# A change to a kernel

A Trainium2 kernel in raw Bass. Each change is traced through the code before it is run; then its result is given, and at the end why.

## The inputs

From the reference program:

~~~python
D_MODEL = 1024
BATCH = 1
SEQ = 512
DEPTH = 2
DEC_BATCH = 8
DEC_SEQ = 4
PAST_LEN = 4096
PAGE_SIZE = 128
MIX_WIDTH = D_MODEL
H_GLA = 4
DV_GLA = (MIX_WIDTH // 2) // H_GLA
DK_GLA = DV_GLA // 2
GATE_RANK = 16
GATE_TEMP = 16.0
H_RET = 4
DK_RET = (MIX_WIDTH // 2) // H_RET
DV_RET = DK_RET
D_FF = ((8 * D_MODEL // 3 + 127) // 128) * 128
CHUNK = 64
ROPE_BASE = 10000.0
EPS = 1e-6
PROJ_SIZES = (H_GLA * DK_GLA, H_GLA * DK_GLA, H_GLA * DV_GLA, H_GLA * DV_GLA, GATE_RANK,
              H_RET * DK_RET, H_RET * DK_RET, H_RET * DV_RET, H_RET * DV_RET)
PROJ_COLS = sum(PROJ_SIZES)
kernel_name = "hymba_gla_retnet_macaron_step"
_drawn_inputs = setup_inputs
def setup_inputs(seed: int = 0) -> dict:
    key = jax.random.key(seed)
    ks = jax.random.split(key, 16)
    f = jnp.float32
    nrm = lambda k, shape, s: jax.random.normal(k, shape, f) * s
    return {
        "x_prompt": nrm(ks[0], (BATCH, SEQ, D_MODEL), 1.0),
        "x_sample": nrm(ks[1], (DEC_BATCH, DEC_SEQ, D_MODEL), 1.0),
        "state_gla": nrm(ks[2], (DEPTH, DEC_BATCH, H_GLA, DK_GLA, DV_GLA), 2.0),
        "state_ret": nrm(ks[3], (DEPTH, DEC_BATCH, H_RET, DK_RET, DV_RET), 2.0),
        "norm_g": 1.0 + nrm(ks[4], (DEPTH, 6, D_MODEL), 0.05),
        "w1_gu": nrm(ks[5], (DEPTH, D_MODEL, 2 * D_FF), D_MODEL ** -0.5),
        "w1_down": nrm(ks[6], (DEPTH, D_FF, D_MODEL), D_FF ** -0.5),
        "w2_gu": nrm(ks[7], (DEPTH, D_MODEL, 2 * D_FF), D_MODEL ** -0.5),
        "w2_down": nrm(ks[8], (DEPTH, D_FF, D_MODEL), D_FF ** -0.5),
        "w_in": nrm(ks[9], (DEPTH, D_MODEL, PROJ_COLS), D_MODEL ** -0.5),
        "w_a2": nrm(ks[10], (DEPTH, GATE_RANK, H_GLA * DK_GLA), GATE_RANK ** -0.5),
        "b_a": nrm(ks[11], (DEPTH, H_GLA * DK_GLA), 0.1),
        "gn_gla": 1.0 + nrm(ks[12], (DEPTH, H_GLA * DV_GLA), 0.05),
        "gn_ret": 1.0 + nrm(ks[13], (DEPTH, H_RET * DV_RET), 0.05),
        "w_out": nrm(ks[14], (DEPTH, MIX_WIDTH, D_MODEL), MIX_WIDTH ** -0.5),
    }
def setup_inputs(seed=0):
    import zlib
    import numpy as np
    out = dict(_drawn_inputs(seed))
    spreads = {}
    factors = {}
    for name, (base, spread) in spreads.items():
        noise = np.random.default_rng([zlib.crc32(name.encode()), seed]).standard_normal(out[name].shape)
        drawn = base * np.exp(spread * noise) if base else spread * noise
        out[name] = __import__('jax').numpy.asarray(drawn.astype(out[name].dtype))
    for name, factor in factors.items():
        out[name] = (out[name] * factor).astype(out[name].dtype)
    return out
~~~

## The kernel

This version passes the check below. Parts that the changes do not touch are left out, as marked.

~~~python
from contextlib import ExitStack
import concourse.bass as bass
from concourse import mybir
F32 = mybir.dt.float32
F32R = mybir.dt.float32r
U8 = mybir.dt.uint8
ALU = mybir.AluOpType
ACT = mybir.ActivationFunctionType
AX = mybir.AxisListType
P = 128
EPS = 1e-6
LN_EXP = "natural_log_exp_and_others"
GATE_TEMP = 16.0
SPLIT_SLOTS = 4
UNITS = 4
UNIT_KT = 8
CH = 128
LEVELS = (64, 32, 16, 8, 4, 2, 1)
PLAIN_GROUPS = 3
TERM_INPUTS = (4, 5, 6, 0, 1, 2, 3)
C_ORDER = ("c11", "u2", "u3", "u4_c22", "c12", "c21")
class Signal:
    def __init__(self, sem, per_layer):
        self.sem, self.per = sem, per_layer
    def at(self, l, i):
        return l * self.per + (i + 1)
def const_layout(HR, T, TS, NS):
    cols, at = {}, 0
# ... lines 29 to 31 left out
        cols[name] = (at, at + n)
        at += n
    return cols, at
def trunk_kernel(nc, x_prompt, x_sample, state_gla, state_ret, norm_g, w1_gu, w1_down, w2_gu, w2_down,
                 w_in, w_a2, b_a, gn_gla, gn_ret, w_out, consts, masks,
                 y_prompt, y_sample, gla_p, ret_p, gla_s, ret_s, gammas):
    DEPTH, NS, HG, DKG, DV = state_gla.shape
    HR, DKR = state_ret.shape[2:4]
    TP, D = x_prompt.shape[1:]
    DS = x_sample.shape[1]
    TS = NS * DS
    T = TP + TS
    HALF = T // 2
    TA = 2 * CH
    TOK = (slice(0, TA), slice(TA, T))
    KD = D // P
    KP = KD // 2
    FF = w1_down.shape[1]
    KF = FF // P
    GR = w_a2.shape[1]
    NCH = TP // CH
    HA = HG + HR
    QT = HG * DKG // P
# ... lines 55 to 60 stand in the diff
    V_GLA = DEPTH * NN * KD
    V_RET = V_GLA + DEPTH * HG
    V_BA = V_RET + DEPTH * HR
# ... lines 64 to 74 left out
    DOWN_GROUPS, OUT_GROUPS = KD, KD // UNITS
    UP = (0, PLAIN_GROUPS + DOWN_GROUPS + len(IN_GROUPS) + OUT_GROUPS)
    DOWN = (UP[0] + PLAIN_GROUPS, UP[1] + PLAIN_GROUPS)
    WIN = DOWN[0] + DOWN_GROUPS
    WOUT = WIN + len(IN_GROUPS)
    GROUPS = DOWN[1] + DOWN_GROUPS
    NL = len(LEVELS)
    TILE0 = 2 * PLAIN_GROUPS
    NPAIR = KF - TILE0
    TH = T // 2
    KH = KD // 2
    NTERM = len(TERM_INPUTS)
    FIRST_HIGH = 4
    LATE = (NTERM - FIRST_HIGH) * KH
# ... lines 89 to 103 left out
    S = NCH
# ... lines 105 to 112 left out
    STATS_AT, SUMS_AT = (2, 2, 4), 3
# ... lines 114 to 119 left out
    with ExitStack() as ctx:
        def sb(name, shape, dt=F32):
            return ctx.enter_context(nc.sbuf_tensor(name, shape, dt))
        def sem(name):
            return ctx.enter_context(nc.semaphore(name))
        def sig(name, per_layer):
            return Signal(sem(name), per_layer)
        def overlay(*tensors):
            out = []
            with ExitStack() as place:
                for name, shape, dt in tensors:
                    out.append(place.enter_context(nc.sbuf_tensor(name, shape, dt)))
            return out
        x = sb("x", [P, KD, T])
        raw = sb("raw", [P, UNITS, UNIT_KT, P])
        w_hi = sb("w_hi", [P, SPLIT_SLOTS, UNIT_KT // 2, P], F32R)
        w_lo = sb("w_lo", [P, SPLIT_SLOTS, UNIT_KT // 2, P], F32R)
# ... lines 137 to 144 stand in the diff
        sq = sb("sq", [P, 2, T])
        tmp = sb("tmp", [P, 2, T])
# ... lines 147 to 152 stand in the diff
        xs_hi, xs_lo = overlay(("xs_hi", [P, KD, T], F32R), ("xs_lo", [P, KD, T], F32R))
        y, = overlay(("y", [P, KD, T], F32))
        _, held = overlay(("ahead_of_held", [P, KD * T], F32), ("held", [P, HELD, 2, P], F32R))
        ret_state, gla_state, v_gla_s, v_split, k_split = overlay(
            ("ret_state", [P, HR, NS, DV], F32), ("gla_state", [P, QT, NS, DV], F32),
            ("v_gla_s", [TS, HG, P], F32), ("v_split", [P, HA, P], F32R),
            ("k_split", [P, HR * P + QT * P], F32R))
# ... lines 160 to 165 stand in the diff
        _, t_2 = overlay(("ahead_of_t_2", [P, (LATE + TILE0) * T], F32), ("t_2", [P, KH, TH], F32))
        _, xn = overlay(("ahead_of_xn", [P, (KF + 9) * T], F32), ("xn", [P, 4, KH, TH], F32))
        _, first_t1 = overlay(("ahead_of_first_t1", [P, (KF + 17) * T], F32), ("first_t1", [P, 2, KH, TH], F32R))
        _, first_t3_hi = overlay(("ahead_of_first_t3", [P, (KF - 2) * T], F32), ("first_t3_hi", [P, KH, TH], F32R))
        _, first_t3_lo = overlay(("ahead_of_first_t3_lo", [P, (KF + 9) * T], F32), ("first_t3_lo", [P, KH, TH], F32R))
# ... lines 171 to 192 left out
        _, y_out, o_lo, o_hi = overlay(("ahead_of_v_t", [P, 7 * QT * T + QT * HALF], F32), ("y_out", [P, KD, T], F32),
                                       ("o_lo", [P, HA, T], F32R), ("o_hi", [P, HA, T], F32R))
        assert KD == HA == 2 * HR
        _, x_sq = overlay(("ahead_of_g_t", [P, (7 * QT + HA) * T + QT * HALF], F32), ("x_sq", [P, KD, T], F32))
        _, q_lvl = overlay(("ahead_of_g_t2", [P, (7 * QT + HA) * T + QT * HALF], F32), ("q_lvl", [P, QT, HALF], F32))
        _, w_third = overlay(("ahead_of_a_gla", [P, (7 * QT + 2 * HA + 2 * HR) * T + QT * HALF], F32),
                             ("w_third", [P, UNIT_KT, 2, P], F32R))
        _, w_fourth = overlay(("ahead_of_fourth", [P, 7 * QT * T + QT * HALF - 2 * UNIT_KT * P], F32),
# ... lines 201 to 207 left out
        ps = ctx.enter_context(nc.psum_tensor("ps", [P, 8, 512], F32))
        ps_row = ps.rearrange("p b c -> p (b c)")
        def pair(i):
            at = 2 * i * 512 + 512 - TA
# ... lines 212 to 217 stand in the diff
        def c(name, parts=P):
            a, b = cc[name]
# ... lines 220 to 225 stand in the diff
        cos, sin = c("cos"), c("sin")
        def gain(l, n, k):
            return vecs[:, bass.ds(l * (NN * KD) + (n * KD + k), 1)]
        def post_gain(l, q, k):
            return vecs[:, bass.ds(l * (NN * KD) + ((2 * q + 1) * KD + k), 1)]
# ... lines 231 to 234 left out
        raw_ready = [sem(f"raw_ready{i}") for i in range(UNITS)]
# ... lines 236 to 238 left out
        split_used = [sem(f"split_used{i}") for i in range(SPLIT_SLOTS)]
# ... lines 240 to 248 left out
        Y_AT = (0, KD + 1, 2 * KD + 3)
        y_sq, y_read = sig("y_sq", 3 * KD + 4), sig("y_read", 3 * KD + 4)
# ... lines 251 to 258 left out
        pair_loaded = [sem(f"pair_loaded{u}") for u in range(UNITS)]
        sum_ready, term_high, term_done = sig("sum_ready", 2 * NPAIR * 4), sig("term_high", 2 * NPAIR * NTERM), sig("term_done", 2 * NPAIR * NTERM)
        outer_ready, inner_ready = sig("outer_ready", 2 * (3 * NPAIR - 1)), sig("inner_ready", 2 * (4 * NPAIR + 1))
        t1_moved, t3_moved = sig("t1_moved", 2 * 2), sig("t3_moved", 2 * 2)
        kept_ready, c_ready = sig("kept_ready", 2 * NPAIR), sig("c_ready", 2 * NPAIR * len(C_ORDER))
# ... lines 264 to 269 stand in the diff
        swapped, rot_parts, rotated = sig("swapped", 2 * HR), sig("rot_parts", 2 * HR), sig("rotated", 2 * HR)
        silu_done = sig("silu_done", HA)
# ... lines 272 to 297 left out
        def wait(eng, signal, l, i):
            eng.wait_ge(signal.sem, signal.at(l, i))
        def split_slot(u, half):
            return 2 * (u % 2) + half
        def half_units(kt):
            return (0, 0, (kt + 1) // 2), (1, (kt + 1) // 2, kt // 2)
        UNIT_ORDER = tuple((u, half) for u in range(UNITS) for half in range(2))
        PAIR_ORDER = ((0, 0), (1, 0), (0, 1), (1, 1)) + UNIT_ORDER[4:]
        def wait_unit(eng, g, u):
            eng.wait_ge(split_used[split_slot(u, 1)], 2 * g + (u // 2 + 2))
# ... lines 308 to 322 left out
        def wait_done(eng, l, f, n, j):
            wait(eng, term_done, l, (f * NPAIR + n) * NTERM + j)
# ... lines 325 to 331 left out
        def wait_c(eng, l, f, n, which):
            wait(eng, c_ready, l, (f * NPAIR + n) * len(C_ORDER) + C_ORDER.index(which))
        def wait_slot(eng, l, f, n, j):
            if n:
                wait_done(eng, l, f, n - 1, j)
            elif j < SPLIT_SLOTS:
                eng.wait_ge(split_used[j], 2 * plain_end(l, f) + 1)
            elif (l, f) != (0, 0):
                wait_done(eng, l, f - 1, NPAIR - 1, j)
# ... lines 341 to 351 left out
        def xb_part(c_, part, n):
            if c_ == 0 and n < T1_MOVE + 1 + part:
                return first_t1[:, part]
# ... lines 355 to 360 stand in the diff
            wait_unit(eng, l * GROUPS + (WIN + (t - 1) // UNITS), (t - 1) % UNITS)
        def y_buf(q):
            return y_out if q == 1 else y
        held_ends = [sum(DOWN_KT[:u + 1]) * 2 * P for u in HELD_UNITS]
        needs = [min(n for n, end in enumerate(held_ends) if end >= min((k + 1) * T, held_ends[-1])) for k in range(KD)]
# ... lines 366 to 373 left out
        def weight_place(u, half, k0, n, keep, own=None):
            if own is not None:
                return own[:, k0:k0 + n, 0, :], own[:, k0:k0 + n, 1, :]
            if keep:
                at = sum(DOWN_KT[:u]) + k0
# ... lines 379 to 390 left out
        def _(sp):
            sp.dma_start(cst[:, :], consts[:, 0:TAB0]).then_inc(loaded, 16)
            for c_ in range(NCH // 2):
                sp.dma_start(x_tok[:, c_, :], x_prompt[0, c_ * P:(c_ + 1) * P, :]).then_inc(x_loaded[c_], 16)
            def unit(g, u, rows, kt):
                sp.wait_ge(split_ready[split_slot(u, 1)], 2 * g + (u // 2 + 1))
                sp.sem_inc(units_issued, 1)
                sp.dma_start(raw[:, u, 0:kt, :], rows.rearrange("(k p) m -> p k m", p=P)).then_inc(raw_ready[u], 16)
            def k_parts(g, w, l, cols, kts):
                k0 = 0
                for u in range(UNITS):
                    unit(g, u, w[l, k0 * P:(k0 + kts[u]) * P, cols], kts[u])
                    k0 += kts[u]
            def load_next(l, f, n, e, w_gu, w_down):
                u = 2 * (n % 2) + e
                if n < 2:
                    sp.wait_ge(split_ready[split_slot(u, 1)], 2 * plain_end(l, f) + (u // 2 + 1))
                elif e == 0:
                    wait_sum(sp, l, f, n - 2, SUM_ORDER[min(n - 2, 2)][3])
                    wait_term(sp, l, f, n - 2, 1)
                else:
                    wait_term(sp, l, f, n - 2, 6)
                if n < NPAIR:
                    col = (TILE0 + n) * P + e * FF
# ... lines 415 to 423 stand in the diff
                sp.dma_start(h_away[2 * l + f, :, t - AWAY0, :], low_away[:, :].bitcast(F32)).then_inc(sent_away, 16)
            def fetch(l, f, part):
                wait_done(sp, l, f, NPAIR - 1, part)
                t0, t1 = AWAY0 + part * KH, min(AWAY0 + (part + 1) * KH, AWAY1)
# ... lines 428 to 433 stand in the diff
                        unit(l * GROUPS + UP[f] + i, u, w_gu[l, :, bass.ds(i * (2 * P) + (u // 2 * P + u % 2 * FF), P)], KD)
                for n in range(2):
                    for e in range(2):
                        load_next(l, f, n, e, w_gu, w_down)
                load_next(l, f, 2, 0, w_gu, w_down)
                for n in range(NPAIR):
                    load_next(l, f, n + 2, 1, w_gu, w_down)
                    if AWAY0 <= TILE0 + n - 1 < AWAY1:
# ... lines 442 to 456 stand in the diff
                    for u in range(UNITS):
                        unit(l * GROUPS + (WIN + j), u, w_in[l, :, col + u * P:col + (u + 1) * P], KD)
                for j in range(OUT_GROUPS):
                    for u in range(UNITS):
                        unit(l * GROUPS + (WOUT + j), u, w_out[l, :, j * (UNITS * P) + u * P:j * (UNITS * P) + (u + 1) * P], KD)
                    if j == 0:
                        sp.wait_ge(in_read.sem, l * NIN + NIN)
# ... lines 464 to 471 left out
            sp.wait_ge(y_copied, 4)
            sp.dma_start(y_rows[:, 0:2, :], y_tok[:, 0:2, :]).then_inc(stored, 16)
            sp.wait_ge(y_copied, 6)
            sp.dma_start(y_rows[:, 2:4, 0:W], y_tok[:, 2:4, 0:W]).then_inc(stored, 16)
            sp.wait_ge(y_copied_dve, 2)
            sp.dma_start(y_rows[:, 2:4, W:2 * W], y_tok[:, 2:4, W:2 * W]).then_inc(stored, 16)
# ... lines 478 to 482 left out
        def _(pool):
# ... lines 484 to 486 left out
            def group(g, kts, order=UNIT_ORDER, keep=(), own={}):
                for i, (u, half) in enumerate(order):
                    _, k0, n = half_units(kts[u])[half]
                    hi, lo = weight_place(u, half, k0, n, u in keep, own.get(u))
                    pool.wait_ge(hi_split, g * (2 * UNITS) + (i + 1))
                    pool.tensor_tensor(lo, raw[:, u, k0:k0 + n, :], hi.bitcast(F32), ALU.subtract)\
                        .then_inc(split_ready[split_slot(u, half)], 1)
# ... lines 494 to 499 left out
            def mask_queries(l):
# ... lines 501 to 507 left out
                for n, src, dst in ((QT, q_dec, q_gla_s), (HR, q_r, q_ret_s)):
                    for b0, nb in ((0, NS - 1), (NS - 1, 1)):
                        t0, at, step_ = TP + b0 * DS, b0 * (TS + DS), (TS + DS if nb > 1 else DS)
# ... lines 511 to 520 left out
            for l in range(DEPTH):
                for f in range(2):
# ... lines 523 to 525 left out
                    for n, j in POOL_LOWS:
                        if j == 6 and n + 1 < NPAIR:
                            wait_sum(pool, l, f, n + 1, 1)
                        elif j == 6:
                            wait(pool, h_ready, l, f * KF + TILE0 + n - 1)
# ... lines 531 to 538 stand in the diff
                        pool.tensor_tensor(a_w[:, :, GR:2 * GR], a_raw[:, :, :], a_w[:, :, 0:GR].bitcast(F32),
                                           ALU.subtract).then_inc(a_split.sem, 1)
                        group(l * GROUPS + WIN, FULL_KT, own=THIRD_OWN)
                        with pool.Fori(1, len(IN_GROUPS)) as i:
                            group(l * GROUPS + WIN + i, FULL_KT)
# ... lines 544 to 548 left out
        def _(pe):
            for s in range(SPLIT_SLOTS):
                pe.sem_inc(split_used[s], 1)
            def wait_split(g, u, half):
                pe.wait_ge(split_ready[split_slot(u, half)], 2 * g + (u // 2 + 3))
# ... lines 554 to 559 left out
            def unit(g, u, kt, hi, lo, k0, bank, first, last, before_k=None, halves=(0, 1), turn=0):
                for half, h0, n in half_units(kt):
                    if half not in halves:
                        continue
                    s = split_slot(u, half)
                    wait_split(g, u, half)
                    for k in range(n):
                        if before_k:
                            before_k(k0 + h0 + k)
                        mm = products(w_hi[:, s, k, :], w_lo[:, s, k, :], hi, lo, k0 + h0 + k, bank, first and h0 + k == 0,
                                      last and h0 + k == kt - 1, turn=turn)
                    mm.then_inc(split_used[s], 1)
# ... lines 572 to 650 left out
            def ffn(l, f):
                g0 = l * GROUPS + UP[f]
# ... lines 653 to 657 left out
                unit(g0, 3, KD, xs_hi, xs_lo, 0, 6, True, True,
                     before_k=lambda k: pre_stats(l, 2 * f) if k == SUMS_AT else None)
                for i in range(1, PLAIN_GROUPS):
                    for par in range(2):
                        wait(pe, up_scaled, l, f * TILE0 + 2 * i + par - 2)
# ... lines 663 to 665 left out
                wait_c(pe, l, f, NPAIR - 1, "u4_c22")
                def wait_h(k):
                    if not AWAY0 <= k < AWAY1:
                        wait(pe, h_ready, l, f * KF + k)
                    elif (k - AWAY0) % KH == 0:
                        pe.wait_ge(fetched[(k - AWAY0) // KH], 16 * (2 * l + f + 1))
                def down_tile(m, par, before_k=None):
                    k0 = 0
                    for u in range(UNITS):
# ... lines 675 to 690 stand in the diff
                for a, order in ((0, (0, 1, 2, 3)), (1, (3, 0, 1, 2))):
                    for u in order:
                        for half, h0, n in half_units(DOWN_KT[u]):
                            s = split_slot(u, half)
# ... lines 695 to 697 left out
                            for k in range(n):
                                kx = starts[u] + h0 + k
                                mm = products(wh[:, k, :], wl[:, k, :], h_hi, h_lo, kx, 2, u == order[0] and h0 + k == 0,
                                              u == order[-1] and h0 + k == DOWN_KT[u] - 1, parts=(a,), turn=LATE)
                                if k == n - 1 and a == (0 if u in HELD_UNITS else 1):
                                    mm.then_inc(split_used[s], 1)
# ... lines 704 to 742 left out
            def level_scores(l, n):
# ... lines 744 to 749 left out
                for c_ in range(NCH):
                    for hh in range(QT):
                        at = (c_ * QT + hh) * (CH // 2)
# ... lines 753 to 1046 left out
        def _(act):
# ... lines 1048 to 1060 left out
            def split_high(g, u, kts, halves_of=(0, 1), keep=False, own=None):
                for half in halves_of:
                    if half == 0:
                        act.wait_ge(raw_ready[u], g * 16 + 16)
                    _, k0, n = half_units(kts[u])[half]
                    if not keep and own is None:
                        act.wait_ge(split_used[split_slot(u, half)], 2 * g + (u // 2 + 1))
                    hi, _ = weight_place(u, half, k0, n, keep, own)
                    act.activation(hi, raw[:, u, k0:k0 + n, :], ACT.Copy).then_inc(hi_split, 1)
# ... lines 1070 to 1124 left out
            def xb_split(l, f, c_):
                if c_ in (4, 5):
                    wait(act, xn_ready, l, f * KD + (KH - 1 if c_ == 4 else KD - 1))
                else:
                    if c_ != 2:
                        wait(act, t_ready, l, f * 4 + {6: 2, 0: 1, 1: 3, 3: 4}[c_] - 1)
                    if c_ in (2, 3):
                        act.wait_ge(split_used[SPLIT_SLOTS - 1], 2 * plain_end(l, f) + 1)
                act.activation(xb_part(c_, 0, 0), xb_source(c_), ACT.Copy).then_inc(xb_high.sem, 1)
            def move_part(l, f, n):
                if n in (T3_MOVE, T3_MOVE + 1):
                    act.wait_ge(xb_ready.sem, xb_ready.at(l, f * NTERM + 4))
                    act.activation(xb[:, 1, n - T3_MOVE], xb_part(1, n - T3_MOVE, 0), ACT.Copy).then_inc(t3_moved.sem, 1)
                elif n in (T1_MOVE, T1_MOVE + 1):
                    act.wait_ge(xb_ready.sem, xb_ready.at(l, f * NTERM + 3))
                    act.activation(xb[:, 0, n - T1_MOVE], xb_part(0, n - T1_MOVE, 0), ACT.Copy).then_inc(t1_moved.sem, 1)
            def keep(l, f, n):
# ... lines 1142 to 1146 left out
                act.activation(kept, ps[:, 0, 0:TH], ACT.Copy).then_inc(kept_ready.sem, 1)
            def silu_pair(l, f, n):
                wait_c(act, l, f, n, "c12")
                act.activation(tmp[:, 0, :], tmp[:, 0, :], ACT.Silu).then_inc(pair_silu.sem, 1)
            def pair_high(l, f, n):
                wait(act, h_made, l, f * NPAIR + n)
# ... lines 1153 to 1159 stand in the diff
                    term_split(l, f, n, 6)
                    pair_high(l, f, n - 1)
# ... lines 1162 to 1177 left out
            def up(l, f):
# ... lines 1179 to 1196 left out
                    term_split(l, f, 0, j)
                for n in range(NPAIR):
# ... lines 1199 to 1205 stand in the diff
                g = first_group(l + q // 2, (q + 1) % 3)
                for u, half in units:
                    split_high(g, u, FULL_KT, (half,))
            def split_before(l, q, g0, m):
# ... lines 1210 to 1214 left out
            def split_behind(l, q, g0, m):
                if q != 1:
                    split_high(g0 + m + 1, 1, DOWN_KT, (1,), keep=(m + 2 == KD))
                    split_high(g0 + m + 1, 2, DOWN_KT, keep=(m + 2 == KD))
                    split_high(g0 + m + 1, 3, DOWN_KT)
                elif m + 2 < KD - 1:
                    split_high(g0 + (m + 2) // UNITS, (m + 2) % UNITS, FULL_KT, own=w_third if m + 2 == KD - 2 else None)
# ... lines 1222 to 1242 stand in the diff
                        after_tile(l, m)
                if q == 1:
                    first_units(l, q, UNIT_ORDER[0:2])
                    wait(act, out_part_done, l, 0)
                    evict(l, q, KD - 2, TOK[0])
# ... lines 1248 to 1266 left out
                last = q == 2 and l == DEPTH - 1
# ... lines 1268 to 1446 left out
        def _(dve):
# ... lines 1448 to 1616 left out
            def up(l, f):
# ... lines 1618 to 1650 left out
                for n in range(NPAIR):
                    pair_window(l, f, n)
# ... lines 1653 to 1658 stand in the diff
                wait(dve, y_sq, l, Y_AT[q] + m)
                if m > 1:
                    wait(dve, acc_step, l, q * (KD - 2) + m - 2)
                cols = TOK[0] if q == 1 and m == KD - 2 else slice(0, T)
                dve.tensor_tensor(acc[:, cols], sq[:, 0, :] if m == 1 else acc[:, cols], sq[:, m % 2, cols], ALU.add)\
                   .then_inc(acc_step.sem, 1)
            def residual(l, q, pre=None):
# ... lines 1666 to 1668 left out
                for a in range(2):
# ... lines 1670 to 1675 left out
                    def add_y(j):
                        wait(dve, y_scaled, l, (2 * q + a) * KP + j)
                        xj = x[:, 2 * j:2 * j + 2, TOK[a]]
                        dve.tensor_tensor(xj, xj, y_buf(q)[:, 2 * j:2 * j + 2, TOK[a]], ALU.add).then_inc(x_ready.sem, 1)
# ... lines 1680 to 1706 left out
            def rotate(l, n):
                buf, scale = (q_r, 1.0) if n < HR else (k_r, DKR ** -0.5)
# ... lines 1709 to 1909 left out
            def update_sample_state(l, i):
# ... lines 1911 to 1913 left out
                if h < HG:
                    rows, q = slice(h % 2 * DKG, (h % 2 + 1) * DKG), h // 2
# ... lines 1916 to 1961 left out
                    o = dve.tensor_copy(cst[i * TS:(i + 1) * TS, cc[name][0]:cc[name][1]], c(name, TS))
            o.then_inc(tables_spread, 1)
# ... lines 1964 to 1971 stand in the diff
                        wait(dve, pre_ready, l, 1)
                        dve.wait_ge(tables_loaded, 16 * l + 16)
# ... lines 1974 to 2045 left out
                for m in range(KD):
                    add_squares(l, 1, m)
                    for i in DELTAS_BEHIND.get(m, ()) if m > 1 else ():
                        update_sample_state(l, i)
                        if i + 2 < HA:
# ... lines 2051 to 2058 stand in the diff
                dve.tensor_copy(y_tok[:, c_, W:2 * W], ps[:, 2 * c_ + 1, :]).then_inc(y_copied_dve, 1)
            dve.wait_ge(y_turned, 5)
            dve.tensor_copy(y_tok[0:TS, NCH, W:2 * W], ps[0:TS, 2, :]).then_inc(y_copied_dve, 1)
# ... lines 2062 to 2065 left out
def _tables(np, HR, DKR, TP, NS, DS):
    TS = NS * DS
    T = TP + TS
    cols, n = const_layout(HR, T, TS, NS)
# ... lines 2070 to 2075 left out
    half = DKR // 2
# ... lines 2077 to 2103 left out
    return tab, np.concatenate(parts, 1).astype(np.float32), [float(g) for g in gam]
def kernel(**inputs):
# ... lines 2106 to 2112 left out
    DEPTH, NS, HG, DKG, DV = given["state_gla"].shape
    HR, DKR = given["state_ret"].shape[2:4]
    B, TP, D = given["x_prompt"].shape
    DS = given["x_sample"].shape[1]
# ... lines 2117 to 2127 left out
~~~

## The check

Each version is built for the chip and then run in the instruction-level simulator with its race detector on. The run must end, and the outputs must be finite and agree with the reference within bounds. A version can fail by a data race, a semaphore race, a deadlock, NaN or inf, wrong values, a read of memory that it has not written, or a refusal by the build. The simulator fills memory that was never written with NaN and refuses most reads of bytes that still belong to an earlier tile.

## Change 1, to the kernel above

~~~diff
--- before.py
+++ after.py
@@ -55,6 +55,13 @@
     NN = norm_g.shape[1]
     DOWN_KT = [(KF + UNITS - 1 - u) // UNITS for u in range(UNITS)]
     FULL_KT = [KD] * UNITS
+    KPAIRS, ROW_PAIRS = 3, 3
+    BK = 2 * KPAIRS
+    BLOCK_KT = [(KF - BK) // UNITS] * UNITS
+    BLOCK_ROWS = 2 * ROW_PAIRS
+    DOWN_ORDER, DOWN_HIGHS = (0, 2, 3, 1, 5, 4, 6), (0, 1, 3, 2, 4, 5, 6)
+    DOWN_BANK, DOWN_SUM_BANK = {0: 4, 2: 5, 4: 6, 3: 7}, {1: 4, 2: 5, 3: 6, 4: 7}
+    BLOCK_BEHIND = (UNITS, 2, 2)
     HELD_UNITS = (0, 1, 2)
     HELD = sum(DOWN_KT[u] for u in HELD_UNITS)
     cc, _ = const_layout(HR, T, TS, NS)
@@ -137,8 +144,10 @@
         TAB0 = cc["cos"][0]
         cst = sb("cst", [P, TAB0])
         late_hi, late_lo = overlay(("late_hi", [P, 2, KH, P], F32R), ("late_lo", [P, 3, KH, P], F32R))
+        dt_last, down_u2 = overlay(("dt_last", [P, 2, 4, T // 2], F32R), ("down_u2", [P, T // 2], F32))
         tab = sb("tab", [P, consts.shape[1] - TAB0])
         msk = sb("msk", [P, masks.shape[1]], U8)
+        down_lo1, = overlay(("down_lo1", [P, KPAIRS, P], F32R))
         rstd_pre = sb("rstd_pre", [P, T])
         acc = sb("acc", [P, T])
         low_away, = overlay(("low_away", [P, T], F32R))
@@ -147,6 +156,7 @@
         vecs = sb("vecs", [P, NV])
         chunk_decay = sb("chunk_decay", [P, QT, NCH + NS])
         last_hi, = overlay(("last_hi", [P, KH, P], F32R))
+        down_hi5, down_lo0 = overlay(("down_hi5", [P, KPAIRS, P], F32R), ("down_lo0", [P, KPAIRS, P], F32R))
         s_gla = sb("s_gla", [P, 2, 2, QT, DV])
         a_raw = sb("a_raw", [P, KD, GR])
         a_w = sb("a_w", [P, KD, 2 * GR], F32R)
@@ -160,6 +170,8 @@
         _, v_spread, k_spread = overlay(
             ("ahead_of_spread", [P, (HR + QT) * NS * DV + HG * P], F32), ("v_spread", [P, HA, P], F32),
             ("k_spread", [P, HR + QT, P], F32))
+        _, down_his = overlay(("ahead_of_down_his", [P, 4 * T], F32), ("down_his", [P, 5, KPAIRS, P], F32R))
+        _, dt_first = overlay(("ahead_of_dt_first", [P, KD * T], F32), ("dt_first", [P, 2, 2, 4, TH], F32R))
         xb, = overlay(("xb", [P, NTERM, 2, KH, TH], F32R))
         sb("xs_place", [P, 2 * KD * T])
         h_lo, h_hi = overlay(("h_lo", [P, KF, T], F32R), ("h_hi", [P, KF, T], F32R))
@@ -212,6 +224,12 @@
             return ps_row[:, at:at + T]
         def bank_part(bank, a):
             return ps[:, bank, 512 - TA:512] if a == 0 else ps[:, bank + 1, 0:T - TA]
+        def row_half(p, a):
+            return ps[:, 2 * p, 512 - TH:512] if a == 0 else ps[:, 2 * p + 1, 0:TH]
+        def row_pair(p):
+            at = 2 * p * 512 + 512 - TH
+            return ps_row[:, at:at + T]
+        HALVES = (slice(0, TH), slice(TH, T))
         ROOM = 512 - (T - TA)
         STATS_PLACE = ((slice(0, TA), ps[:, 0, 0:TA]), (slice(TA, TA + ROOM), ps[:, 1, T - TA:512]),
                        (slice(TA + ROOM, T), ps[:, 3, T - TA:T - TA + T - TA - ROOM]))
@@ -220,6 +238,28 @@
             return tab[0:parts, a - TAB0:b - TAB0] if a >= TAB0 else cst[0:parts, a:b]
         term_hi = [w_hi[:, j] for j in range(SPLIT_SLOTS)] + [late_hi[:, 0], late_hi[:, 1], last_hi[:, :, :]]
         term_lo = [w_lo[:, j] for j in range(SPLIT_SLOTS)] + [late_lo[:, j] for j in range(NTERM - SPLIT_SLOTS)]
+        down_hi = [down_his[:, i] for i in (2, 3, 0, 1, 4)] + [down_hi5[:, :, :], down_his[:, 2]]
+        down_lo = [down_lo0[:, :, :], down_lo1[:, :, :], w_lo[:, 0:KPAIRS, 2, :], w_lo[:, 0:KPAIRS, 3, :],
+                   w_hi[:, 0:KPAIRS, 2, :], w_hi[:, 0:KPAIRS, 3, :], down_lo0[:, :, :]]
+        DT_AT = {3: 0, 4: 1, 6: 2, 2: 3}
+        def dt_part(kp, part):
+            return dt_first[:, kp, part] if kp < 2 else dt_last[:, part]
+        def dt_source(kp):
+            buf = tmp[:, :, :] if kp == 0 else y[:, 2 * kp - 2:2 * kp, :]
+            return buf.rearrange("p k (h t) -> p (k h) t", h=2)
+        def down_raw(k, e):
+            return raw[:, 0:KPAIRS, BLOCK_KT[0] + 2 * k + e, :]
+        def down_sum_place(i):
+            return ps[:, DOWN_SUM_BANK[i], 0:KPAIRS * P].rearrange("p (k m) -> p k m", k=KPAIRS)
+        def down_source(j):
+            if j in (0, 1, 6):
+                return {0: down_raw(0, 0), 1: down_raw(1, 0), 6: down_raw(1, 1)}[j]
+            return down_sum_place({3: 1, 2: 2, 4: 3, 5: 4}[j])
+        def down_input(j, kp, part):
+            if j in DT_AT:
+                return dt_part(kp, part)[:, DT_AT[j], :]
+            k, cols = 2 * kp + (j != 0), HALVES[j == 5]
+            return (h_hi[:, k, cols], h_lo[:, (k + LATE) % KF, cols])[part]
         kept, u_2, u_3 = rstd_pre[:, 0:TH], acc[:, 0:TH], acc[:, TH:T]
         h_away = nc.dram_tensor("h_away", [2 * DEPTH, P, NAWAY, T], F32).ap()
         ident, ones, eps = c("ident"), c("ones"), c("eps")
@@ -264,6 +304,12 @@
         pair_silu, h_made = sig("pair_silu", 2 * NPAIR), sig("h_made", 2 * NPAIR)
         sent_away, fetched = sem("sent_away"), [sem(f"fetched{i}") for i in range(3)]
         hh_ready, h_ready = sig("hh_ready", 2 * KF), sig("h_ready", 2 * KF)
+        down_loaded = [sem(f"down_loaded{i}") for i in range(KPAIRS)]
+        dt_step, dt_high, dt_low = sig("dt_step", 2 * 5 * KPAIRS), sig("dt_high", 2 * KPAIRS), sig("dt_low", 2 * KPAIRS)
+        down_sum, down_high = sig("down_sum", 2 * 4 * ROW_PAIRS), sig("down_high", 2 * NTERM * ROW_PAIRS)
+        down_low, down_done = sig("down_low", 2 * NTERM * ROW_PAIRS), sig("down_done", 2 * NTERM * ROW_PAIRS)
+        down_kept, combined = sig("down_kept", 2 * ROW_PAIRS), sig("combined", 2 * 4 * ROW_PAIRS)
+        row_added = sig("row_added", 2 * BLOCK_ROWS)
         in_read = sig("in_read", NIN)
         z_ready, z_abs, z_min = sig("z_ready", 1), sig("z_abs", 1), sig("z_min", 1)
         z_exp, z_ln, log_gate, b_ready = sig("z_exp", 1), sig("z_ln", 1), sig("log_gate", 1), sig("b_ready", 1)
@@ -355,6 +401,8 @@
             if c_ == 1 and n < T3_MOVE + 1 + part:
                 return (first_t3_hi, first_t3_lo)[part][:, :, :]
             return xb[:, c_, part]
+        def down_at(f, r, j, order):
+            return (f * ROW_PAIRS + r) * NTERM + order.index(j)
         def wait_away(eng, l, f, t):
             eng.wait_ge(sent_away, 16 * ((2 * l + f) * NAWAY + t - AWAY0 + 1))
         def wait_in_tile(eng, l, t):
@@ -415,9 +463,9 @@
                     sp.dma_start(raw[:, u, :, :], w_gu[l, :, col:col + P].rearrange("(k p) m -> p k m", p=P))\
                         .then_inc(pair_loaded[u], 16)
                 else:
-                    k0 = sum(DOWN_KT[:u])
-                    sp.dma_start(raw[:, u, 0:DOWN_KT[u], :],
-                                 w_down[l, k0 * P:(k0 + DOWN_KT[u]) * P, 0:P].rearrange("(k p) m -> p k m", p=P))\
+                    k0 = BK + sum(BLOCK_KT[:u])
+                    sp.dma_start(raw[:, u, 0:BLOCK_KT[u], :],
+                                 w_down[l, k0 * P:(k0 + BLOCK_KT[u]) * P, 0:P].rearrange("(k p) m -> p k m", p=P))\
                         .then_inc(raw_ready[u], 16)
             def send_away(l, f, t):
                 wait(sp, h_ready, l, f * KF + t)
@@ -428,6 +476,13 @@
                 wait_away(sp, l, f, t1 - 1)
                 sp.dma_start(h_lo[:, t0 - AWAY0:t1 - AWAY0, :].bitcast(F32), h_away[2 * l + f, :, t0 - AWAY0:t1 - AWAY0, :])\
                     .then_inc(fetched[part], 16)
+            def down_blocks(l, f, r, w_down):
+                if r:
+                    sp.wait_ge(down_low.sem, down_low.at(l, down_at(f, r - 1, 6, DOWN_HIGHS)))
+                for kp in range(KPAIRS):
+                    rows = w_down[l, 2 * kp * P:(2 * kp + 2) * P, 2 * r * P:(2 * r + 2) * P]
+                    sp.dma_start(raw[:, kp, BLOCK_KT[kp]:BLOCK_KT[kp] + 4, :].rearrange("p (k r) m -> p k (r m)", k=2),
+                                 rows.rearrange("(k p) m -> p k m", p=P)).then_inc(down_loaded[kp], 16)
             def ffn(l, f, w_gu, w_down):
                 with sp.Fori(0, PLAIN_GROUPS) as i:
                     for u in range(UNITS):
@@ -442,15 +497,23 @@
                         send_away(l, f, TILE0 + n - 1)
                     if n + 3 < NPAIR + 2:
                         load_next(l, f, n + 3, 0, w_gu, w_down)
+                down_blocks(l, f, 0, w_down)
                 for part in range(3):
                     fetch(l, f, part)
-                with sp.Fori(1, DOWN_GROUPS // 2) as m:
-                    k_parts(l * GROUPS + DOWN[f] + m, w_down, l, bass.ds(m * P, P), DOWN_KT)
+                for m in range(1, BLOCK_ROWS):
+                    for u in range(UNITS):
+                        k0 = BK + sum(BLOCK_KT[:u])
+                        unit(l * GROUPS + DOWN[f] + m, u, w_down[l, k0 * P:(k0 + BLOCK_KT[u]) * P, m * P:(m + 1) * P],
+                             BLOCK_KT[u])
+                    if m % 2 == 0:
+                        down_blocks(l, f, m // 2, w_down)
+                sp.wait_ge(down_low.sem, down_low.at(l, down_at(f, ROW_PAIRS - 1, 6, DOWN_HIGHS)))
+                k_parts(l * GROUPS + DOWN[f] + KD - 2, w_down, l, slice((KD - 2) * P, (KD - 1) * P), DOWN_KT)
                 if f == 0:
-                    wait_done(sp, l, f, NPAIR - 1, 6)
+                    sp.wait_ge(down_done.sem, down_done.at(l, down_at(f, ROW_PAIRS - 1, 6, DOWN_ORDER)))
+                    sp.wait_ge(combined.sem, combined.at(l, (f * ROW_PAIRS + ROW_PAIRS - 1) * 4 + 3))
                     sp.dma_start(tab[:, :], consts[:, TAB0:]).then_inc(tables_loaded, 16)
-                with sp.Fori(DOWN_GROUPS // 2, DOWN_GROUPS) as m:
-                    k_parts(l * GROUPS + DOWN[f] + m, w_down, l, bass.ds(m * P, P), DOWN_KT)
+                k_parts(l * GROUPS + DOWN[f] + KD - 1, w_down, l, slice((KD - 1) * P, KD * P), DOWN_KT)
             for l in range(DEPTH):
                 ffn(l, 0, w1_gu, w1_down)
                 for j, (_, col) in enumerate(IN_GROUPS):
@@ -531,8 +594,9 @@
                         elif (n, j) == (1, 0):
                             wait(pool, h_ready, l, f * KF + TILE0 - 1)
                         term_low(l, f, n, j)
-                    with pool.Fori(0, DOWN_GROUPS - 1) as i:
-                        group(l * GROUPS + DOWN[f] + i, DOWN_KT)
+                    with pool.Fori(0, BLOCK_ROWS) as i:
+                        group(l * GROUPS + DOWN[f] + i, BLOCK_KT)
+                    group(l * GROUPS + DOWN[f] + KD - 2, DOWN_KT)
                     group(l * GROUPS + DOWN[f] + KD - 1, DOWN_KT, keep=HELD_UNITS)
                     if f == 0:
                         wait(pool, a_high, l, 0)
@@ -675,16 +739,52 @@
                         unit(l * GROUPS + DOWN[f] + m, u, DOWN_KT[u], h_hi, h_lo, k0, 2 * par, u == 0, u == UNITS - 1,
                              before_k=before_k, turn=LATE)
                         k0 += DOWN_KT[u]
-                down_tile(0, 0, before_k=wait_h)
-                down_tile(1, 1)
-                with pe.Fori(1, DOWN_GROUPS // 2 - 1) as i:
-                    for par in range(2):
-                        pe.wait_ge(y_read.sem, l * y_read.per + i * 2 + (Y_AT[2 * f] + par - 1))
-                        down_tile(i * 2 + par, par)
+                for r in range(ROW_PAIRS):
+                    for e in range(2):
+                        m = 2 * r + e
+                        if r:
+                            wait(pe, y_read, l, Y_AT[2 * f] + m - 2)
+                        for u in range(UNITS):
+                            if e and u == BLOCK_BEHIND[r]:
+                                down_terms(l, f, r)
+                            row_unit(l, f, m, u, wait_h if m == 0 else None)
+                    if BLOCK_BEHIND[r] == UNITS:
+                        down_terms(l, f, r)
                 wait(pe, y_read, l, Y_AT[2 * f] + KD - 4)
                 down_tile(KD - 2, 0)
                 wait(pe, y_read, l, Y_AT[2 * f] + KD - 3)
                 last_down_tile(l, f)
+            def row_unit(l, f, m, u, before_k=None):
+                g, p = l * GROUPS + DOWN[f] + m, m % 2
+                for half, h0, n in half_units(BLOCK_KT[u]):
+                    s = split_slot(u, half)
+                    wait_split(g, u, half)
+                    for k in range(h0, h0 + n):
+                        kx = BK + sum(BLOCK_KT[:u]) + k
+                        if before_k:
+                            before_k(kx)
+                        first, last = kx == BK, kx == KF - 1
+                        for i, (w, v, kv) in enumerate(((w_hi, h_hi, kx), (w_hi, h_lo, (kx + LATE) % KF), (w_lo, h_hi, kx))):
+                            for a in range(2):
+                                ends = last and i == 2 and p == 1 and (a == 1 or BLOCK_BEHIND[m // 2] < UNITS)
+                                mm = pe.matmul(row_half(p, a), w[:, s, k - h0, :], v[:, kv, HALVES[a]],
+                                               start=(first and i == 0), stop=ends)
+                    mm.then_inc(split_used[s], 1)
+            def down_terms(l, f, r):
+                if r == 0:
+                    pe.wait_ge(dt_low.sem, dt_low.at(l, f * KPAIRS + KPAIRS - 1))
+                pe.wait_ge(down_low.sem, down_low.at(l, down_at(f, r, 5, DOWN_HIGHS)))
+                for j in DOWN_ORDER:
+                    if j == 6:
+                        pe.wait_ge(down_low.sem, down_low.at(l, down_at(f, r, 6, DOWN_HIGHS)))
+                    own = j in DOWN_BANK
+                    out = ps[:, DOWN_BANK[j], 0:TH] if own else {1: row_half(0, 0), 5: row_half(0, 1), 6: row_half(1, 0)}[j]
+                    ends = own or j != 6 or BLOCK_BEHIND[r] == UNITS
+                    for kp in range(KPAIRS):
+                        for i, (w, part) in enumerate(((down_hi, 0), (down_hi, 1), (down_lo, 0))):
+                            mm = pe.matmul(out, w[j][:, kp, :], down_input(j, kp, part),
+                                           start=(own and kp == 0 and i == 0), stop=(ends and kp == KPAIRS - 1 and i == 2))
+                    mm.then_inc(down_done.sem, 1)
             def last_down_tile(l, f):
                 g = l * GROUPS + DOWN[f] + KD - 1
                 starts = [sum(DOWN_KT[:u]) for u in range(UNITS)]
@@ -1153,7 +1253,7 @@
                 act.activation(h_hi[:, TILE0 + n, :], tmp[:, 1, :], ACT.Copy).then_inc(hh_ready.sem, 1)
             def down_split(l, f, u, half):
                 wait_done(act, l, f, NPAIR - 1, split_slot(u, half))
-                split_high(l * GROUPS + DOWN[f], u, DOWN_KT, (half,))
+                split_high(l * GROUPS + DOWN[f], u, BLOCK_KT, (half,))
             def pair_window(l, f, n):
                 more = n + 1 < NPAIR
                 if n:
@@ -1199,7 +1299,7 @@
                     pair_window(l, f, n)
                 pair_high(l, f, NPAIR - 1)
                 for u in (2, 3):
-                    split_high(l * GROUPS + DOWN[f], u, DOWN_KT)
+                    split_high(l * GROUPS + DOWN[f], u, BLOCK_KT)
             def first_units(l, q, units):
                 if q == 2 and l == DEPTH - 1:
                     return
@@ -1222,21 +1322,65 @@
                 elif m + 2 < KD:
                     split_high(g0 + (m + 2) // UNITS, (m + 2) % UNITS, FULL_KT, (1,), own=w_fourth)
             def evict(l, q, m, cols=slice(0, T)):
-                tile = pair((2 if q == 1 else 0) + m % 2)[:, cols]
+                tile = row_pair(m % 2) if q != 1 and m < BLOCK_ROWS else pair((2 if q == 1 else 0) + m % 2)[:, cols]
                 if m >= 2:
                     wait(act, acc_step, l, q * (KD - 2) + max(m - 2, 1) - 1)
                 act.activation(sq[:, m % 2, cols], tile, ACT.Square).then_inc(y_sq.sem, 1)
                 act.activation(y_buf(q)[:, m, cols], tile, ACT.Copy, scale=post_gain(l, q, m))\
                     .then_inc(y_read.sem, 1)
+            def down_term_high(l, f, r, j):
+                if j in (0, 1, 6):
+                    for kp in range(KPAIRS):
+                        act.wait_ge(down_loaded[kp], 16 * ((2 * l + f) * ROW_PAIRS + r + 1))
+                else:
+                    act.wait_ge(down_sum.sem, down_sum.at(l, (f * ROW_PAIRS + r) * 4 + (2 if j == 4 else 3)))
+                if j == 6:
+                    act.wait_ge(down_done.sem, down_done.at(l, down_at(f, r, 0, DOWN_ORDER)))
+                act.activation(down_hi[j], down_source(j), ACT.Copy).then_inc(down_high.sem, 1)
+            def down_keep(l, f, r):
+                act.wait_ge(down_done.sem, down_done.at(l, down_at(f, r, 0, DOWN_ORDER)))
+                act.activation(tmp[:, 0, 0:TH], ps[:, DOWN_BANK[0], 0:TH], ACT.Copy).then_inc(down_kept.sem, 1)
+            def row_evict(l, q, m):
+                act.wait_ge(row_added.sem, row_added.at(l, q // 2 * BLOCK_ROWS + m))
+                evict(l, q, m)
+            def block_rows(l, q, g0):
+                f = q // 2
+                for kp in range(KPAIRS):
+                    act.wait_ge(dt_step.sem, dt_step.at(l, (f * KPAIRS + kp) * 5 + 4))
+                    act.activation(dt_part(kp, 0), dt_source(kp), ACT.Copy).then_inc(dt_high.sem, 1)
+                for r in range(ROW_PAIRS):
+                    if r:
+                        for u in (2, 3):
+                            split_high(g0 + 2 * r, u, BLOCK_KT)
+                    for j in DOWN_HIGHS[0:NTERM - 1]:
+                        down_term_high(l, f, r, j)
+                    for u in range(UNITS):
+                        split_high(g0 + 2 * r + 1, u, BLOCK_KT)
+                    if r == 0:
+                        for u in (0, 1):
+                            split_high(g0 + 2, u, BLOCK_KT)
+                    down_keep(l, f, r)
+                    down_term_high(l, f, r, 6)
+                    row_evict(l, q, 2 * r)
+                    if r == 1:
+                        for u in (0, 1):
+                            split_high(g0 + 4, u, BLOCK_KT)
+                    if r + 1 < ROW_PAIRS:
+                        row_evict(l, q, 2 * r + 1)
             def post_norm(l, q, g0, last_unit, after_tile=None):
                 if q != 1:
                     act.preload_act_table_set(LN_EXP)
                 if q == 0:
                     act.wait_ge(a_loaded, l * 16 + 16)
                     act.activation(a_w[:, :, 0:GR], a_raw[:, :, :], ACT.Copy).then_inc(a_high.sem, 1)
-                for m in range(KD - 1 if q != 1 else KD - 2):
+                if q != 1:
+                    block_rows(l, q, g0)
+                for m in range(0 if q == 1 else BLOCK_ROWS - 1, KD - 1 if q != 1 else KD - 2):
                     split_before(l, q, g0, m)
-                    wait_unit(act, *last_unit(g0, m))
+                    if q != 1 and m < BLOCK_ROWS:
+                        act.wait_ge(row_added.sem, row_added.at(l, q // 2 * BLOCK_ROWS + m))
+                    else:
+                        wait_unit(act, *last_unit(g0, m))
                     evict(l, q, m)
                     split_behind(l, q, g0, m)
                     if after_tile:
@@ -1653,6 +1797,90 @@
                 take_c(l, f, NPAIR - 1, "c21")
                 pair_product(l, f, NPAIR - 1)
                 pair_low(l, f, NPAIR - 1)
+            def input_blocks(l, f, kp):
+                at, x4 = (f * KPAIRS + kp) * 5, dt_source(kp)
+                k = 2 * kp
+                wait(dve, h_ready, l, f * KF + KF - 1)
+                dve.tensor_tensor(x4.rearrange("p (k h) t -> p k h t", k=2),
+                                  h_hi[:, k:k + 2, :].bitcast(F32).rearrange("p k (h t) -> p k h t", h=2),
+                                  h_lo[:, k + LATE:k + LATE + 2, :].bitcast(F32).rearrange("p k (h t) -> p k h t", h=2),
+                                  ALU.add).then_inc(dt_step.sem, 1)
+                dve.wait_ge(dt_step.sem, dt_step.at(l, at))
+                dve.tensor_tensor(x4[:, 0, :], x4[:, 1, :], x4[:, 0, :], ALU.subtract).then_inc(dt_step.sem, 1)
+                dve.wait_ge(dt_step.sem, dt_step.at(l, at + 1))
+                dve.tensor_tensor(x4[:, 1, :], x4[:, 3, :], x4[:, 1, :], ALU.subtract).then_inc(dt_step.sem, 1)
+                dve.wait_ge(dt_step.sem, dt_step.at(l, at + 2))
+                dve.tensor_tensor(x4[:, 3, :], x4[:, 3, :], x4[:, 0, :], ALU.subtract).then_inc(dt_step.sem, 1)
+                dve.wait_ge(dt_step.sem, dt_step.at(l, at + 3))
+                dve.tensor_tensor(x4[:, 2, :], x4[:, 2, :], x4[:, 3, :], ALU.subtract).then_inc(dt_step.sem, 1)
+            def input_low(l, f, kp):
+                dve.wait_ge(dt_high.sem, dt_high.at(l, f * KPAIRS + kp))
+                dve.tensor_tensor(dt_part(kp, 1), dt_source(kp), dt_part(kp, 0).bitcast(F32), ALU.subtract)\
+                   .then_inc(dt_low.sem, 1)
+            def down_sums(l, f, r):
+                at = (f * ROW_PAIRS + r) * 4
+                for kp in range(KPAIRS):
+                    dve.wait_ge(down_loaded[kp], 16 * ((2 * l + f) * ROW_PAIRS + r + 1))
+                if r:
+                    dve.wait_ge(combined.sem, combined.at(l, (f * ROW_PAIRS + r) * 4 - 1))
+                else:
+                    wait_c(dve, l, f, NPAIR - 1, "c21")
+                dve.tensor_tensor(down_sum_place(1), down_raw(0, 1), down_raw(1, 1), ALU.add).then_inc(down_sum.sem, 1)
+                dve.wait_ge(down_sum.sem, down_sum.at(l, at))
+                dve.tensor_tensor(down_sum_place(2), down_sum_place(1), down_raw(0, 0), ALU.subtract).then_inc(down_sum.sem, 1)
+                dve.tensor_tensor(down_sum_place(3), down_raw(0, 0), down_raw(0, 1), ALU.subtract).then_inc(down_sum.sem, 1)
+                dve.wait_ge(down_sum.sem, down_sum.at(l, at + 1))
+                dve.tensor_tensor(down_sum_place(4), down_raw(1, 0), down_sum_place(2), ALU.subtract).then_inc(down_sum.sem, 1)
+            def down_term_low(l, f, r, j):
+                dve.wait_ge(down_high.sem, down_high.at(l, down_at(f, r, j, DOWN_HIGHS)))
+                dve.tensor_tensor(down_lo[j], down_source(j), down_hi[j].bitcast(F32), ALU.subtract).then_inc(down_low.sem, 1)
+            def combine_rows(l, f, r):
+                at = (f * ROW_PAIRS + r) * 4
+                def wait_term_done(j):
+                    dve.wait_ge(down_done.sem, down_done.at(l, down_at(f, r, j, DOWN_ORDER)))
+                dve.wait_ge(down_kept.sem, down_kept.at(l, f * ROW_PAIRS + r))
+                wait_term_done(2)
+                dve.tensor_tensor(down_u2[:, :], ps[:, DOWN_BANK[2], 0:TH], tmp[:, 0, 0:TH], ALU.add).then_inc(combined.sem, 1)
+                wait_term_done(3)
+                dve.wait_ge(combined.sem, combined.at(l, at))
+                dve.tensor_tensor(tmp[:, 0, TH:T], ps[:, DOWN_BANK[3], 0:TH], down_u2[:, :], ALU.add).then_inc(combined.sem, 1)
+                down_term_low(l, f, r, 6)
+                wait_term_done(5)
+                dve.wait_ge(combined.sem, combined.at(l, at + 1))
+                dve.tensor_tensor(row_pair(0), row_pair(0), tmp[:, 0, :], ALU.add).then_inc(row_added.sem, 1)
+                wait_term_done(4)
+                if r:
+                    dve.wait_ge(row_added.sem, row_added.at(l, f * BLOCK_ROWS + 2 * r - 1))
+                dve.tensor_tensor(tmp[:, 1, 0:TH], ps[:, DOWN_BANK[4], 0:TH], down_u2[:, :], ALU.add).then_inc(combined.sem, 1)
+                dve.wait_ge(combined.sem, combined.at(l, at + 2))
+                dve.tensor_tensor(tmp[:, 1, TH:T], ps[:, DOWN_BANK[3], 0:TH], tmp[:, 1, 0:TH], ALU.add)\
+                   .then_inc(combined.sem, 1)
+            def add_second_row(l, f, r):
+                dve.wait_ge(down_done.sem, down_done.at(l, down_at(f, r, 6, DOWN_ORDER)))
+                wait_unit(dve, l * GROUPS + DOWN[f] + 2 * r + 1, UNITS - 1)
+                dve.wait_ge(combined.sem, combined.at(l, (f * ROW_PAIRS + r) * 4 + 3))
+                dve.tensor_tensor(row_pair(1), row_pair(1), tmp[:, 1, :], ALU.add).then_inc(row_added.sem, 1)
+            def down(l, f):
+                q = 2 * f
+                input_blocks(l, f, 0)
+                input_blocks(l, f, 1)
+                input_low(l, f, 0)
+                input_blocks(l, f, 2)
+                input_low(l, f, 1)
+                down_sums(l, f, 0)
+                input_low(l, f, 2)
+                for r in range(ROW_PAIRS):
+                    for j in DOWN_HIGHS[0:NTERM - 1]:
+                        down_term_low(l, f, r, j)
+                    if r:
+                        add_squares(l, q, 2 * r - 1)
+                    combine_rows(l, f, r)
+                    add_squares(l, q, 2 * r)
+                    add_second_row(l, f, r)
+                    if r + 1 < ROW_PAIRS:
+                        down_sums(l, f, r + 1)
+                for m in range(BLOCK_ROWS - 1, KD):
+                    add_squares(l, q, m)
             def add_squares(l, q, m):
                 if m == 0 or m == KD - 1:
                     return
@@ -1964,8 +2192,7 @@
             dve.wait_ge(tables_spread, 1)
             for l in range(DEPTH):
                 up(l, 0)
-                for m in range(KD):
-                    add_squares(l, 0, m)
+                down(l, 0)
                 residual(l, 0, pre=(l, 1))
                 for t in IN_ORDER:
                     if t == IN_ORDER[0]:
@@ -2051,8 +2278,7 @@
                             mask_values(l, i + 2)
                 residual(l, 1, pre=(l, 2))
                 up(l, 1)
-                for m in range(KD):
-                    add_squares(l, 2, m)
+                down(l, 1)
                 residual(l, 2, pre=(l + 1, 0) if l + 1 < DEPTH else None)
             dve.wait_ge(y_turned, 4)
             for c_ in range(NCH // 2, NCH):
~~~

### Trace

1. Hunks in order.
 - Constants: KPAIRS=3, ROW_PAIRS=3, BK=6, BLOCK_KT=[4]*4, orders, banks 4 to 7, `BLOCK_BEHIND=(4,2,2)`.
 - Overlays: `dt_last`/`down_u2` (tab), `down_lo1` (rstd_pre), `down_hi5`/`down_lo0` (s_gla), `down_his`, `dt_first` (xs region).
 - `row_half`, `row_pair`, weight and input tables; eleven new signals, `down_at`.
 - SP: group 0 loads 4 rows per unit, `down_blocks`, new order for groups 1 to 7, later table load.
 - Pool: six groups of BLOCK_KT, then groups 6 and 7.
 - PE: `row_unit`, `down_terms`. ACT: `block_rows`. DVE: `down`.

2. Numbers. T=544, TH=272, KF=22, TILE0=6, NPAIR=16, LATE=12, DOWN_KT=[6,6,5,5]. 6+16=22, so blocks and units cover the contraction once.

3. Is the algebra right? `down_blocks` puts W[k][e] at raw slot 4+2k+e. Sums: 1 = W01+W11, 2 = that − W00, 3 = W00−W01, 4 = W10 − sum 2. Inputs: slot 0 becomes B12−B11, slot 1 B22−B12, slot 3 B22−slot 0, slot 2 B21−slot 3. Terms 0 and 1 use B11 and B21, term 5 uses B22. Row 0 gets P1 in `row_half(0,0)`, term 5 in `row_half(0,1)`, then [P0, U2+P3]. Row 1 gets term 6, whose input is already negated, then [U3, U3+P3]. This is the Winograd form with matching signs; values agree.

4. Do accumulation flags hold? The Trainium skill's PSUM page says `first_mm` clears the bits of a whole bank per quadrant. Row tiles start once in each of banks 0 and 1 (cols 240:512 and 0:272), or 2 and 3. Own terms start in banks 4, 5, 6, 7. Nothing else starts in a row's bank while it is open. Row 0 stops at j=1 and j=5. Row 1 half 0 stops at j=6 when terms are last (r=0), else at unit 3's final product; half 1 always stops in `row_unit`. Every group is closed before DVE reads it.

5. Do sums in banks 4 to 7 collide with terms? PE waits `down_low` for j=5, index 5 of `DOWN_HIGHS`, so all sum reads are over. `down_sums(r+1)` follows `down_done` of 6 and the last `combined`. While ACT takes a high, DVE takes the preceding low from another bank. For j=3, 2 and 5 ACT waits the fourth sum. `down_keep` reads bank 4 before DVE passes `down_kept`. Each DVE op has at most one PSUM input. Clean.

6. Row banks. PE waits `y_read` m−2 before rows 2 to 5; rows 6 and 7 wait 4 and 5. DVE adds to pair 0 after term 5, when PE writes banks 6 and 2, 3. DVE adds to pair 1 after term 6 and `wait_unit` of unit 3, slot 3 ≥ 2g+3. Both adds precede eviction through `row_added`.

7. Who reads `down_his` when y is evicted? It lies at 4T+384i. y[:,4] covers floats 0 to 543 there, so his 0 and his 1 (terms 2 and 3). Row 4 of r=2 is evicted after term 5; the order 0,2,3,1,5 has finished both. y[:,5] reaches his 2, holding term 6, but row 5 waits `down_done` 6. y[:,6] comes later. The tight overlap is covered.

8. `dt_first` at 8T to 16T equals `held` (17·2·128 = 4352 floats = 8T). Held splits are for group 7, after ACT has passed `row_added` 5. `dt_source` in tmp and y[:,0:4] overlays xb part 0; `input_blocks` first waits h_ready of tile 21, which follows the last pair's combination. tmp is overwritten by `down_keep` only after PE passed `dt_low`. `dt_last`+`down_u2` is 2448 floats, within the 2560 of late_hi+late_lo; the table DMA waits for term 6 and combined index 3.

9. Split slots. Block units have halves of 2, using k 0 and 1; `down_lo` uses k 2 and 3 of slots 0 to 2. Group 6 has halves of 3, touching k=2. Its slot 0 needs row 5 unit 2 consumed, which PE does after the terms because `BLOCK_BEHIND[2]=2`. Closed.

10. raw. Block 0 loads after every `load_next`, so readers of pairs 14 and 15 are done. Blocks r+1, and group 6 which reaches slots 4 and 5, wait `down_low` of 6 for the previous round. That low comes after its high and after `down_sums` on DVE's in-order queue. raw_ready gets one increment per unit for groups 0 to 7; units_issued stays 28.

11. Deadlock, r=0: SP loads m=1, then m=2, each behind splits ACT makes before `down_keep`. PE runs rows 0 and 1, then starts the terms behind `dt_low` and lows 0 to 5; term 6, the last, also waits low 6. Block 1 waits low 6, which needs term 0. r=1: ACT splits m=2 u2,u3, takes highs, splits m=3 u0 to u3; slot reuse for u2,u3 needs PE past m=3 u0,u1, which run before the terms. r=2 is the same; group 6 loads after low 6, before ACT asks. No cycle.

12. sq and acc. Eviction 2 waits acc_step 0, from `add_squares(1)` ahead of `combine_rows` in r=1. Evictions 4, 5, 6 wait squares 2, 3, 4. DVE issues 1,2 / 3,4 / 5,6. Each has its y_sq beforehand.

13. Same-engine reads after writes: dt_step +0 to +3, combined 0, 1, 2 and down_sum 0, 1 are all waited. Weight buffers across rounds: ACT's next highs follow `row_evict` of row 2r+1, which implies term 6. `down_his[2]` and `down_lo0` reuse for j=6 waits term 0.

14. PE skips `wait_h` for k<6; kx=6 waits a later h_ready, and away parts at 10, 14, 18 would still be met. AWAY0's line is left out, but (k+12)%22 fits 10.

15. `down_hi5`+`down_lo0` is 768 floats, where last_hi took 512. Floats 512 to 767 belong to the second half of s_gla. Its readers and the state store are left out; no printed line shows an unordered access there.
 `down_lo1` takes 384 of rstd_pre, whose earlier printed user `kept` is done.

16. Forecast: the riskiest new access is y[:,4] over `down_his`, closed by term 5 preceding `row_added` of row 4. The s_gla tail stays the residual doubt, a possible race with the state store. The printed lines support a pass.

Verdict before the run: it passes the check (chance of passing: 77 in 100).

### Result

The version passed the check. It also gave the right result on a Trainium2 chip.

## Why change 1 passed

A near version failed with a data race:

~~~text
PsumBankConflict: PSUM bank conflict (core 0): Activation READ(ps) and the earlier DVE READ(ps) both use PSUM bank 4, partitions 0-31, and nothing orders them: the earlier instruction is DVE instruction #355 and engine Activation is only synchronized with DVE instructions through #354.
Prior Instruction I-26435 : DVE TensorTensor wait:S[down_sum]>=1 out=[dt.float32@ps_set+2560:[[4096, 128], [1, 384]]] in=[dt.float32@ps_set+2048:[[4096, 128], [1, 384]], dt.float32@raw_set+512:[[4096, 128], [1024, 3], [1, 128]]] op=AluOpType.subtract  update:S[down_sum]++1
[cut]
~~~

From that version to this one:

~~~diff
--- before.py
+++ after.py
@@ -239,5 +239,5 @@
         term_hi = [w_hi[:, j] for j in range(SPLIT_SLOTS)] + [late_hi[:, 0], late_hi[:, 1], last_hi[:, :, :]]
         term_lo = [w_lo[:, j] for j in range(SPLIT_SLOTS)] + [late_lo[:, j] for j in range(NTERM - SPLIT_SLOTS)]
-        down_hi = [down_his[:, j] for j in range(5)] + [down_hi5[:, :, :], down_his[:, 0]]
+        down_hi = [down_his[:, i] for i in (2, 3, 0, 1, 4)] + [down_hi5[:, :, :], down_his[:, 2]]
         down_lo = [down_lo0[:, :, :], down_lo1[:, :, :], w_lo[:, 0:KPAIRS, 2, :], w_lo[:, 0:KPAIRS, 3, :],
                    w_hi[:, 0:KPAIRS, 2, :], w_hi[:, 0:KPAIRS, 3, :], down_lo0[:, :, :]]
@@ -506,6 +506,6 @@
                         unit(l * GROUPS + DOWN[f] + m, u, w_down[l, k0 * P:(k0 + BLOCK_KT[u]) * P, m * P:(m + 1) * P],
                              BLOCK_KT[u])
-                    if m % 2 and m + 1 < BLOCK_ROWS:
-                        down_blocks(l, f, (m + 1) // 2, w_down)
+                    if m % 2 == 0:
+                        down_blocks(l, f, m // 2, w_down)
                 sp.wait_ge(down_low.sem, down_low.at(l, down_at(f, ROW_PAIRS - 1, 6, DOWN_HIGHS)))
                 k_parts(l * GROUPS + DOWN[f] + KD - 2, w_down, l, slice((KD - 2) * P, (KD - 1) * P), DOWN_KT)
@@ -1334,5 +1334,5 @@
                         act.wait_ge(down_loaded[kp], 16 * ((2 * l + f) * ROW_PAIRS + r + 1))
                 else:
-                    act.wait_ge(down_sum.sem, down_sum.at(l, (f * ROW_PAIRS + r) * 4 + (3, 2, 4, 5).index(j)))
+                    act.wait_ge(down_sum.sem, down_sum.at(l, (f * ROW_PAIRS + r) * 4 + (2 if j == 4 else 3)))
                 if j == 6:
                     act.wait_ge(down_done.sem, down_done.at(l, down_at(f, r, 0, DOWN_ORDER)))
~~~

The delicate place is the handover of the weight sums in PSUM from DVE to ACT. `down_sums` writes sum 1 to bank 4. It then reads bank 4 to form sum 2 in bank 5, and reads bank 5 to form sum 4 in bank 7.

The first sum ACT takes is term 3, whose source is sum 1 in bank 4. In the near version `(3, 2, 4, 5).index(j)` gave 0 for that term, so ACT started after the first increment.

The message shows this pair. DVE #355 waits `S[down_sum]>=1`, reads offset 2048 (bank 4) and writes offset 2560 (bank 5). ACT is ordered only through #354. The address was already written; the unordered access is DVE's read of the bank as input to sum 2, its second access there after the write.

The passing line uses `(2 if j == 4 else 3)`. Terms 3, 2 and 5 wait for the fourth sum. Term 4 comes after terms 3 and 2 in `DOWN_HIGHS`, so it is covered too. Later, each `down_term_low` waits for its own `down_high`, so DVE's read of a bank follows ACT's.

The deciding rule is in the message and in the Trainium skill's PSUM page: two engines may not touch one bank and quadrant at once, reads against reads included. They agree. The near version on a chip: not run.

The trace in hindsight. The forecast was right. Step 5 covers the reported fault: "For j=3, 2 and 5 ACT waits the fourth sum" holds the wait that the near version lacked for j=3 and j=2 (for j=5 its index was already 3); step 16 ranked `down_his` as the riskiest new access, and the diff from the near version changes its places too. Recounted and correct: 4352 floats for `dt_first` and `held`, 2448 against 2560, 768 against 512, and 28 for `units_issued`. Step 14 guessed AWAY0 as 10. Step 8's placing of the held splits leans partly on the unprinted body of `split_before`. Step 15 left the users of the s_gla tail open. The passing check reported no race there, and the chip gave the right result.

To carry over. When DVE builds chained sums in PSUM and ACT reads them, make ACT's wait cover DVE's last access to that bank before the handover, including its reads as input to a later sum, not only the write that produced the value.
